# A change to a kernel

A Trainium2 kernel in raw Bass. Each change is traced through the code before it is run; then its result is given, and at the end why.

## The inputs

From the reference program:

~~~python
D_MODEL = 1024
BATCH = 1
SEQ = 512
DEPTH = 2
GRID_W = 64
CTX_LEN = 256
N_EVEN = (DEPTH + 1) // 2
N_ODD = DEPTH // 2
RNN_WIDTH = D_MODEL // 2
LRU_HEADS = 8
LRU_HEAD_DIM = RNN_WIDTH // LRU_HEADS
LRU_CONV = 4
LRU_C = 8.0
LRU_A_MIN = 0.9
LRU_A_MAX = 0.999
HYENA_WIDTH = D_MODEL // 2
HYENA_ORDER = 2
HYENA_SHORT_CONV = 3
FILTER_EMB = 33
FILTER_HIDDEN = 64
HYENA_DECAY_TARGET = 1e-2
HYENA_FAST_PCT = 0.3
HYENA_SLOW_PCT = 1.5
HYENA_SHIFT = 0.05
IN_WIDTH = 2 * RNN_WIDTH + (HYENA_ORDER + 1) * HYENA_WIDTH
CONF_KERNEL = 31
N_EXPERTS = 16
EC_CAPACITY = 2
EXPERT_FF = 1024
N_MOD = 6
EPS = 1e-6
DEPTH_2 = 1
N_MIXERS = 4
MIX_WIDTH = 256
HEAD_DIM = 64
N_HEADS = 4
NORM_EPS = 1e-6
NEG_INF = -1e30
GDN_CONV = 4
GDN_CHUNK = 64
SG_CHUNK = 128
SG_GROUPS = 4
SG_GROUP_DIM = MIX_WIDTH // SG_GROUPS
RWKV_DECAY_RANK = 64
RWKV_A_RANK = 64
RWKV_GN_EPS = 64e-5
RW_WIDTH = 3 * MIX_WIDTH + RWKV_DECAY_RANK + RWKV_A_RANK
NSA_KV_DIM = HEAD_DIM
NSA_CMP_LEN = 32
NSA_SEL_BLOCK = 64
def setup_inputs(seed=0):
    out = dict(first_inputs(seed))
    for name, value in second_inputs(seed + 1).items():
        if name != "x":
            out[name + "_2"] = value
    return out
def setup_inputs(seed=0):
    import zlib
    import numpy as np
    out = dict(_drawn_inputs(seed))
    spreads = {}
    factors = {'conv_a_b': 2.772,
     'lru_br': 51.932,
     'lru_bi': 27.395,
     'conv_b_b': 6.671,
     'filt_freq': 2.904,
     'cf_b1': 8.0,
     'cf_dw_b': 7.293,
     'cf_ln_b': 8.0,
     'cf_b2': 8.0,
     'sg_ln_gain_2': 4.685,
     'sg_ln_bias_2': 32.819,
     'sg_b_s_2': 3.004,
     'rw_w_up_2': 3.293,
     'rw_a0_2': 5.545,
     'rw_k_k_2': 136.26,
     'rw_k_a_2': 3.283,
     'rw_gn_bias_2': 8.0,
     'nsa_cmp_pos_2': 4.99,
     'gdn_norm_2': 2.736,
     'rw_gn_gain_2': 2.978}
    for name, (base, spread) in spreads.items():
        noise = np.random.default_rng([zlib.crc32(name.encode()), seed]).standard_normal(out[name].shape)
        drawn = base * np.exp(spread * noise) if base else spread * noise
        out[name] = jnp.asarray(drawn.astype(out[name].dtype))
    for name, factor in factors.items():
        out[name] = (out[name] * factor).astype(out[name].dtype)
    return out
~~~

## The kernel

This version passes the check below. Parts that the changes do not touch are left out, as marked.

~~~python
import itertools
import math
import numpy as np
import concourse.bass as bass
from concourse import mybir
F32 = mybir.dt.float32
ALU = mybir.AluOpType
ACT = mybir.ActivationFunctionType
AXX = mybir.AxisListType.X
P = 128
T = 512
D = 1024
KD = D // P
NT = T // P
TC = 256
NE = 16
NPAIR = NE // 2
CAP = 2 * T // NE
FF = 1024
# ... lines 20 to 31 left out
NCMP = T // 16 - 1
SLOPES = [2.0 ** (-8.0 * (h + 1) / 4) for h in range(4)]
NRING = 9
# ... lines 35 to 37 left out
HALVES = [slice(0, 64), slice(64, 128)]
# ... lines 39 to 63 left out
def shape_constants():
# ... lines 65 to 95 left out
    put("cdist", cd.reshape(P, -1))
# ... lines 97 to 109 left out
def dft_constants():
# ... lines 111 to 119 left out
    fwd = fwd.reshape(2, P, 2 * T).transpose(1, 0, 2).reshape(P, -1)
    inv = inv.reshape(2 * NT, P, half).transpose(1, 0, 2).reshape(P, -1)
# ... lines 122 to 124 left out
    folded = folded.reshape(2, P, 2 * T).transpose(1, 0, 2).reshape(P, -1)
# ... lines 126 to 133 left out
    win = win.reshape(NT, P, RW).transpose(1, 0, 2).reshape(P, -1)
    return [np.ascontiguousarray(a.astype(np.float32)) for a in (fwd, inv, folded, z.T, win)]
class Kernel:
    def __init__(self, nc, a, known):
        self.nc, self.a, self.known, self.counted = nc, a, known, {}
        self.sems, self.count = {}, {}
# ... lines 140 to 142 left out
        self.X = sb("residual", [P, KD, T])
        self.H = sb("normed", [P, KD, T])
# ... lines 145 to 147 left out
        self.MOD = sb("mods", [P, 2, 48, 2])
# ... lines 149 to 156 left out
        self.bank = [nc.alloc_psum_tensor(f"bank{i}", [P, 512], F32) for i in range(8)]
        self.base = -(-nc.sbuf_base // 32) * 32
    def sem(self, name):
        if name not in self.sems:
            self.sems[name] = self.nc.alloc_semaphore(name)
            self.count[name] = 0
        return self.sems[name]
    def up(self, sem, name=None, step=1):
        s = self.sem(sem)
        self.count[sem] += step
        if name is not None:
            assert name not in self.counted, name
            self.counted[name] = (sem, self.count[sem])
        return s, step
    def at(self, name):
        sem, value = self.known[name] if self.known else ("vector", 1)
        return self.sem(sem), value
    def vec(self, ins, name=None):
        ins.then_inc(*self.up("vector", name))
        self.nc.vector.wait_ge(self.sems["vector"], self.count["vector"])
    def act(self, ins, name=None):
        ins.then_inc(*self.up("scalar", name))
        self.nc.scalar.wait_ge(self.sems["scalar"], self.count["scalar"])
    def mm(self, out, lhsT, rhs, start=True, stop=True):
        return self.nc.tensor.matmul(out, lhsT, rhs, start=start, stop=stop, skip_group_check=True)
    def turn(self, out, in_, n=P):
        return self.nc.tensor.transpose(out, in_, self.con("ident", 0, n, 0, n))
# ... lines 184 to 189 stand in the diff
    def con(self, name, i=0, n=None, p0=0, p1=P):
        o = COFF[name] + i
        return self.C[p0:p1, o:o + (n if n is not None else dict(CONST)[name] - i)]
    def blocks(self, name, i):
# ... lines 194 to 222 left out
def most_of(filler):
    for n in itertools.count():
# ... lines 225 to 227 left out
def strips_tensor(k, name, c, kd, src, b):
    t = k.nc.tensor
    t.wait_ge(*k.at(f"{name}.sq{c}"))
    for g in range(4):
        ins = k.mm(k.bank[b][32 * g:32 * g + 32, 0:P], k.con("ones", 0, 32), src[:, g * P:(g + 1) * P], c == 0, c == kd - 1)
    ins.then_inc(*k.up("tensor", f"{name}.sum{c}"))
def square_scalar(k, name, c, dst, src, ready, scale=1.0):
    k.nc.scalar.wait_ge(*k.at(ready))
    k.act(k.nc.scalar.activation(dst, src, ACT.Square, scale=scale), f"{name}.sq{c}")
# ... lines 237 to 257 left out
def modulated_vector(k, name, norm, b, src, slot, dst):
    v = k.nc.vector
    v.wait_ge(*k.at(f"{norm}.spread"))
    for c in range(KD):
        k.vec(v.scalar_tensor_tensor(out=dst(c), in0=src(c), scalar=k.GA[:, slot, c:c + 1], in1=k.bank[b][:, :],
# ... lines 263 to 275 left out
        k.act(k.nc.scalar.activation(dst(c), dst(c), ACT.Identity, bias=shift(c)), f"{name}.shifted{c}")
def gain_vector(k, slot, norm, off, layer, scale_chunk, r=0):
    v = k.nc.vector
    k.vec(v.tensor_scalar(k.GA[:, slot, :], k.MOD[:, layer, scale_chunk:scale_chunk + 8, r], 1.0, None, ALU.add))
# ... lines 280 to 282 left out
def project_steps(k, name, sources, free=(None, None)):
    p = k.nc.sync
    for i, src in enumerate(sources):
        last = f"{name}.mm{i - 2}" if i >= 2 else free[i]
        if last:
            p.wait_ge(*k.at(last))
        p.dma_start(k.W[:, i % 2, :, :], src).then_inc(*k.up(f"w{i % 2}", f"{name}.w{i}", 16))
        yield
def project_tensor(k, name, n_chunks, rhs, n, behind=None, ready=None):
# ... lines 292 to 322 left out
def pairs_tensor(k, f, name, x, n_pairs, behind, ready=None):
    t = k.nc.tensor
    def product(dst, w, y, start=True):
# ... lines 326 to 380 left out
    def add(x, y, e, done=None):
# ... lines 382 to 407 left out
def dwconv_vector(k, dst, src, n, wname, w0, stride, ntap, lead, bname=None, b0=0, name=None):
    v, last = k.nc.vector, [j for j in range(ntap) if j != lead][-1]
# ... lines 410 to 434 left out
        k.vec(v.scalar_tensor_tensor(out=tmp3, in0=tmp3, scalar=1.0 / d, in1=tmp2, op0=ALU.add, op1=ALU.mult))
    k.vec(v.scalar_tensor_tensor(out=tmp, in0=tmp3, scalar=1.0, in1=tmp, op0=ALU.add, op1=ALU.mult))
    k.vec(v.tensor_scalar(x, x, 0.0, None, ALU.max))
    k.vec(v.scalar_tensor_tensor(out=x, in0=tmp, scalar=2.0, in1=x, op0=ALU.mult, op1=ALU.add), f"{name}.softplus")
# ... lines 439 to 443 left out
ROWS = [(layer, n) for layer in range(2) for n in range(24)]
NEARLY = 4 * KD
def adaln_sync(k, wm, lo, hi, free=()):
    p, slots = k.nc.sync, wm.shape[1]
    for n in range(lo, hi):
        layer, j = ROWS[n]
# ... lines 450 to 453 left out
        src = k.a["w_mod"][layer].rearrange("(k p) c -> k p c", p=P)[j % KD][:, (j // KD) * 2048:(j // KD + 1) * 2048]
        p.dma_start(wm[:, (n - lo) % slots, :], src).then_inc(*k.up(f"wm{lo}_{(n - lo) % slots}", f"ad.w{n}", 16))
# ... lines 456 to 476 left out
        ins = k.turn(k.bank[4 + g % 2][:, j * P:(j + 1) * P], rows[:, j * P:(j + 1) * P])
# ... lines 478 to 492 left out
def mods_vector(k, g):
    v, layer, i = k.nc.vector, g // 3, g % 3
# ... lines 495 to 507 left out
        self.both = at.sb("filt_both", [P, RW])
        self.hid = at.sb("hidden", [P, 2, T])
        self.back = at.sb("hidden_back", [P, T // 2])
# ... lines 511 to 517 left out
class Mixer:
    def __init__(self, k):
        at = Place(k.nc, k.base)
# ... lines 521 to 528 left out
        self.slot = lru.sb("lru_slots", [P, 2, 2, 3, T])
        more = lru.then()
# ... lines 531 to 551 left out
def data_loads(k, m):
# ... lines 553 to 555 left out
    s.dma_start(k.X[:, :, :], a["x_fm"].rearrange("p (k t) -> p k t", k=KD)).then_inc(*k.up("x_in", "x.in", 16))
    s.dma_start(f.folded[:, :, :], a["folded"].rearrange("p (k t) -> p k t", k=2)).then_inc(*k.up("folded", "sp.folded", 16))
def filter_hidden_tensor(k, f, layer):
    t = k.nc.tensor
    t.wait_ge(*k.at(f"sp.w{layer + 1}"))
# ... lines 561 to 602 left out
def taps_tensor(k, f, o):
    t, bank = k.nc.tensor, k.bank
    for n in range(2):
        t.wait_ge(*k.at(f"sp.both{o}"))
        if n == 0 and o == 0:
            t.wait_ge(*k.at("sp.back"))
# ... lines 609 to 621 left out
    t, bank = k.nc.tensor, k.bank
# ... lines 623 to 646 left out
    k.vec(v.scalar_tensor_tensor(out=dst, in0=q, scalar=-c1, in1=dst, op0=ALU.mult, op1=ALU.add))
    k.vec(v.scalar_tensor_tensor(out=dst, in0=q, scalar=-(2 * math.pi - c1), in1=dst, op0=ALU.mult, op1=ALU.add))
    k.vec(v.tensor_scalar(dst, dst, 3.1415925, -3.1415925, ALU.min, ALU.max), name)
def opening_vector(k, m, f):
    v, bank, SPL = k.nc.vector, k.bank, k.SPL
# ... lines 652 to 700 left out
    v, bank, q, parts = k.nc.vector, k.bank, f.q, f.parts
# ... lines 702 to 719 left out
    k.vec(k.nc.vector.scalar_tensor_tensor(out=dst, in0=src, scalar=k.GA[:, slot, c:c + 1], in1=r, op0=ALU.mult, op1=ALU.mult),
          f"{name}.scaled{c}")
# ... lines 722 to 776 left out
def block_tensor(k, n, b, last=None):
    t = k.nc.tensor
    t.wait_ge(*k.at(f"in{n}.w"))
    if last:
        t.wait_ge(*k.at(last))
    for c in range(KD):
        ins = k.mm(k.bank[b][:, :], k.W[:, n % 2, c, :], k.H[:, c, :], c == 0, c == KD - 1)
# ... lines 784 to 790 left out
        ins = k.mm(k.bank[6][:, 0:TC], k.W[:, n % 2, c, :], m.xc[:, c, :], c == 0, c == KD - 1)
# ... lines 792 to 798 left out
    t, bank = k.nc.tensor, k.bank
# ... lines 800 to 807 left out
    s, bank = k.nc.scalar, k.bank
# ... lines 809 to 827 left out
    k.vec(v.scalar_tensor_tensor(out=s, in0=a, scalar=1.0, in1=s, op0=ALU.add, op1=ALU.mult))
    k.vec(v.scalar_tensor_tensor(out=h, in0=a, scalar=1.0, in1=h, op0=ALU.add, op1=ALU.mult))
# ... lines 830 to 847 left out
    t, bank = k.nc.tensor, k.bank
# ... lines 849 to 862 left out
    t, bank = k.nc.tensor, k.bank
# ... lines 864 to 874 left out
    v, bank, kf, sd = k.nc.vector, k.bank, m.kf, m.sd
# ... lines 876 to 887 left out
def hyena_back_tensor(k, m, o):
    t, bank = k.nc.tensor, k.bank
    t.wait_ge(*k.at("hy.idft"))
    t.wait_ge(*k.at(f"hy{o}.product{NT - 1}"))
    for c in range(KR):
# ... lines 893 to 896 left out
        ins.then_inc(*k.up("tensor", f"hy{o}.back{c}"))
def hyena_out_vector(k, m, o, c):
    v, z, b = k.nc.vector, m.pr[:, 8 + c, :], k.bank[c]
    front, back = z[:, 0:T // 2], z[:, T - 1:T // 2 - 1:-1]
    bias = k.vector_of("filt_bias", 4 * o + c)
    v.wait_ge(*k.at(f"hy{o}.back{c}"))
    k.vec(v.scalar_tensor_tensor(out=front, in0=front, scalar=bias, in1=b[:, 0:TC], op0=ALU.mult, op1=ALU.add))
    k.vec(v.scalar_tensor_tensor(out=back, in0=back, scalar=bias, in1=b[:, 0:TC], op0=ALU.mult, op1=ALU.add))
# ... lines 905 to 923 left out
        ins = k.mm(k.bank[4 + i % 4][:, :], out_weights(k, m, i % 3)[:, c, :], m.pr[:, 4 + c, :], c == 0, c == KD - 1)
# ... lines 925 to 948 left out
        k.vec(v.scalar_tensor_tensor(out=k.X[:, i, :], in0=k.bank[4 + i % 4][:, :], scalar=k.MOD[:, 0, 16 + i, 0:1],
                                     in1=k.X[:, i, :], op0=ALU.mult, op1=ALU.add), f"wo.out{i}")
ROWS_BEHIND = (5, 7, 9, 11, 13, 14, 15)
ROWS_WITH = {7: 1, 9: 1, 11: 1, 13: 1, 15: 1, 16: 1, 17: 2, 18: 1}
def mixer0_sync(k, m, experts):
# ... lines 954 to 971 left out
    p.dma_start(k.C[:, NFIRST:], a["consts"][:, NFIRST:]).then_inc(*k.up("consts_more", "consts.more", 16))
# ... lines 973 to 978 left out
    p.dma_start(k.X[:, :, :], a["x_fm"].rearrange("p (k t) -> p k t", k=KD)).then_inc(*k.up("x_in", "x.again", 16))
    out_sync(k, m, experts)
def mixer0_tensor(k, m, experts):
    t = k.nc.tensor
    first = adaln_tensor(k, m.filters.wm, k.cs, 0, KD, k.mrow)
    second = adaln_tensor(k, m.filters.wm, k.cs, KD, 2 * KD, k.mrow)
# ... lines 985 to 1016 left out
    t.wait_ge(*k.at("consts.more"))
    fence(k, "layer0", "tensor")
def mixer0_vector(k, m, experts):
# ... lines 1020 to 1060 left out
    v.wait_ge(*k.at("consts.more"))
# ... lines 1062 to 1065 left out
def mixer0_scalar(k, m):
# ... lines 1067 to 1079 left out
    for c in range(KD):
        square_scalar(k, "e0.n", c, k.H[:, c, :], k.X[:, c, :], f"wo.out{c}")
    s.wait_ge(*k.at("consts.more"))
    fence(k, "layer0", "scalar")
NEARLIER = 4
class Experts:
    def __init__(self, k, layer):
        L, at = f"_{layer}", Place(k.nc, k.base)
        self.layer, self.name = layer, f"e{layer}"
        ring = at.sb("experts" + L, [P, NRING - 2, 4, FF])
# ... lines 1090 to 1096 left out
        self.pt, self.tok = k.R, k.mrow
# ... lines 1098 to 1100 left out
        self.yy = at.sb("y" + L, [P, D])
        self.pm0 = self.yy[:, 0:512].rearrange("p (n e c) -> p n e c", n=NT, e=2)
# ... lines 1103 to 1107 left out
        self.rg = (at if layer else top).sb("router_gain" + L, [P, KD + 1, 32])
        late = Place(k.nc, k.mixed)
        assert at.next <= late.next
        spare = late.sb("spare" + L, [P, 4, FF])
        self.hst = late.sb("hs_t" + L, [P, 2, 4, P])
        assert layer == 0 or late.next <= k.nc.sbuf_usable_end
        self.xs = k.W[:, 1, :, :]
        self.ring = [spare[:, :, :]] + [ring[:, n, :, :] for n in range(NRING - 2)]
# ... lines 1116 to 1134 stand in the diff
        c = slice(2 * h, 2 * h + 2)
        k.nc.sync.dma_start(dst[:, c, :], src[:, c, :]).then_inc(*k.up(f"half{h}{n % 2}", f"{m.name}.w{n}.{h}", 16))
def experts_sync(k, m, first):
    p, last = k.nc.sync, len(m.order)
    for n in range(first, last - 2):
        if n in m.halved:
            for h in range(2):
                p.wait_ge(*k.at(f"{m.name}.begun" if h == 0 else m.used(n - NRING)))
                unit_sync(k, m, n, h)
            continue
# ... lines 1145 to 1159 stand in the diff
    gain_vector(k, 2, "norm2_g", 8 * m.layer, m.layer, 32)
    k.vec(v.memset(m.rg[:, :, :], 0.0))
    k.vec(v.memset(m.rg[:, KD, NE:32], 1.0))
    v.wait_ge(*k.at(f"{m.name}.router"))
    shift = k.MOD[:, m.layer, 24:24 + KD, 0].unsqueeze(2).broadcast_to([P, KD, NE])
# ... lines 1165 to 1168 left out
def route_sums_tensor(k, m, c, squares):
# ... lines 1170 to 1173 left out
    for left, src in ((m.rg[:, c, :], k.X[:, c, :]), (m.rg[:, KD, :], squares)):
        for g in range(4):
            ins = k.mm(b[32 * g:32 * g + 32, 0:P], left, src[:, g * P:(g + 1) * P], c == 0 and src is not squares,
                       c == KD - 1 and src is squares)
    if c == 0:
        ins = k.mm(b[:, P:P + NE], k.con("ones"), m.sh[:, :], False, True)
    ins.then_inc(*k.up("tensor", f"{m.name}.n.sum{c}"))
def route_tensor(k, m):
    t, bank, name = k.nc.tensor, k.bank, m.name
# ... lines 1183 to 1187 left out
        ins = k.turn(bank[2][0:NE, n * P:(n + 1) * P], m.pb[:, n, :])
# ... lines 1189 to 1197 left out
def tokens_tensor(k, m, n):
    t = k.nc.tensor
    for h in range(2):
        if n >= 2:
            t.wait_ge(*k.at(f"{m.name}.ht{n - 2}.{h}"))
        for c in range(4):
            ins = k.turn(k.bank[4 + (2 * n + h) % 4][:, c * P:(c + 1) * P], k.X[:, 4 * h + c, n * P:(n + 1) * P])
        ins.then_inc(*k.up("tensor", f"{m.name}.h_tm{n}.{h}"))
def route_scalar(k, m):
    s, bank, name = k.nc.scalar, k.bank, m.name
# ... lines 1208 to 1212 left out
    for n in range(NT):
# ... lines 1214 to 1217 left out
        s.dma_start(k.a[f"rows{m.layer}"][n * P:(n + 1) * P, :], m.ht[:, n, :]).then_inc(*k.up(f"{name}.rows{n}", f"{name}.kept{n}", 16))
def route_vector(k, m):
    v, bank, name, SM = k.nc.vector, k.bank, m.name, k.SM
# ... lines 1221 to 1232 left out
    k.vec(v.memset(m.pt[:, :], 1.0))
# ... lines 1234 to 1244 left out
    k.vec(v.tensor_tensor_scan(wk[:, 0, :], m.pt[0:NE, :], wk[:, 1, :], 0.0, ALU.mult, ALU.add), f"{name}.ranks")
# ... lines 1246 to 1249 left out
def tell_vector(k, m):
    v = k.nc.vector
    k.vec(v.tensor_tensor_scan(m.tok[:, :], m.pt[:, :], m.pt[:, :], -1.0, ALU.mult, ALU.add))
# ... lines 1253 to 1260 left out
def places_tensor(k, m, i):
    t, b = k.nc.tensor, k.bank[7 if i else 5]
    t.wait_ge(*k.at(f"{m.name}.told" if i < 2 else f"{m.name}.pick{i}"))
    for n in range(NT):
        ins = k.mm(b[:, 0:NE + 1], picked(m, i)[:, n, :, :].rearrange("p e c -> p (e c)"), m.told[:, n, :], n == 0, n == NT - 1)
    ins.then_inc(*k.up("tensor", f"{m.name}.found{i}"))
def places_vector(k, m, i):
# ... lines 1268 to 1272 left out
    for e, r in enumerate(HALVES):
        k.vec(v.tensor_copy(g[r, 1:2], b[r, 2 * i + e:2 * i + e + 1]), f"{m.name}.gate{i}" if e else None)
def give_vector(k, m, i):
    g = m.gate[:, i % 2, :]
    k.vec(k.nc.vector.tensor_scalar(m.pt[:, :], m.tok[:, :], g[:, 0:1], g[:, 1:2], ALU.is_equal, ALU.mult), f"{m.name}.pt{i}")
def fetched(i):
    return i >= NPAIR - NFETCH
def rows_of(m, i):
    return m.ht[:, i - (NPAIR - NFETCH), :]
def rows_pool(k, m):
# ... lines 1283 to 1285 left out
    for i in range(NPAIR - NFETCH, NPAIR):
        g.wait_ge(*k.at(f"{m.name}.place{i}"))
        if i == NPAIR - NFETCH:
            g.wait_ge(*k.at(f"{m.name}.gather{i - 1}.1"))
        g.indirect_dma_start(rows_of(m, i), None, k.a[f"rows{m.layer}"], bass.IndirectOffsetOnAxis(m.place[:, 0:1], 0)).then_inc(
            *k.up(f"{m.name}.fetched{i}", f"{m.name}.xr{i}", 16))
def gather_tensor(k, m, i, h):
    t, b = k.nc.tensor, k.bank[6 + h]
    t.wait_ge(*k.at(f"{m.name}.gate{i}" if i else f"{m.name}.pick0"))
    if fetched(i):
        t.wait_ge(*k.at(f"{m.name}.xr{i}"))
    for c in range(4 * h, 4 * h + 4):
        dst = b[:, (c % 4) * P:(c % 4 + 1) * P]
        if fetched(i):
            ins = k.turn(dst, rows_of(m, i)[:, c * P:(c + 1) * P])
        else:
            for n in range(NT):
                ins = k.mm(dst, m.ht[:, n, c * P:(c + 1) * P], picked(m, i)[:, n, :, :], n == 0, n == NT - 1)
    ins.then_inc(*k.up("tensor", f"{m.name}.gather{i}.{h}"))
def gather_scalar(k, m, i, h):
    k.nc.scalar.wait_ge(*k.at(f"{m.name}.gather{i}.{h}"))
    for c in range(4 * h, 4 * h + 4):
# ... lines 1308 to 1328 stand in the diff
def up_vector(k, m, i, e):
    v = k.nc.vector
    v.wait_ge(*k.at(f"{m.name}.silu{i}.{e}"))
    k.vec(v.tensor_tensor(m.hs[:, e, :], m.hs[:, e, :], k.bank[3 - 2 * e][:, :], ALU.mult), f"{m.name}.hs{i}.{e}")
def hidden_tensor(k, m, i, e):
    t, bank = k.nc.tensor, k.bank
    t.wait_ge(*k.at(f"{m.name}.hs{i}.{e}"))
    for c in range(4):
        ins = k.turn(bank[2 + e][:, c * P:(c + 1) * P], m.hs[:, e, c * P:(c + 1) * P])
    ins.then_inc(*k.up("tensor", f"{m.name}.hidden{i}.{e}"))
# ... lines 1339 to 1389 stand in the diff
        if more:
            gather_tensor(k, m, i + 1, 0)
        hidden_tensor(k, m, i, 1)
        if i:
# ... lines 1394 to 1401 stand in the diff
    route_vector(k, m)
    pick_vector(k, m, 0)
    pick_vector(k, m, 1)
    tell_vector(k, m)
    for i in range(NPAIR):
        if i and i + 1 < NPAIR:
# ... lines 1408 to 1410 left out
        if i + 1 < NPAIR:
# ... lines 1412 to 1422 left out
    scatter_vector(k, m, NPAIR - 1)
    fence(k, m.name, "vector")
def experts_scalar(k, m, behind):
# ... lines 1426 to 1429 left out
    for i in range(NPAIR):
        up_scalar(k, m, i, 0)
        up_scalar(k, m, i, 1)
        hidden_scalar(k, m, i, 0)
        if i + 1 < NPAIR:
            gather_scalar(k, m, i + 1, 0)
# ... lines 1436 to 1446 stand in the diff
    def __init__(self, k):
        at = Place(k.nc, k.base)
        self.wm = at.sb("cf_wmod", [P, 14, 2048])
# ... lines 1450 to 1471 left out
def mixer1_tensor(k, m, experts):
    t, bank = k.nc.tensor, k.bank
    spread_tensor(k, "c0", 2)
    rows = adaln_tensor(k, m.wm, k.cs, NEARLY, len(ROWS), m.rows)
    def means(i):
        if i % 2 and i > 1:
            strips_tensor(k, "cm", i // 2 - 1, KD, m.y[:, i // 2 - 1, :], 3)
    project_tensor(k, "c1", 2 * KD, lambda c: k.H[:, c, :], T, means, "c0.shifted")
    for _ in range(KD):
        next(rows)
    strips_tensor(k, "cm", KD - 1, KD, m.y[:, KD - 1, :], 3)
# ... lines 1483 to 1485 left out
    for c in range(KD):
        strips_tensor(k, "cn", c, KD, k.H[:, c, :], 6)
# ... lines 1488 to 1500 left out
def mixer1_scalar(k, m):
    s = k.nc.scalar
    strips_scalar(k, "c0")
    modulate_scalar(k, "c0", lambda c: k.MOD[:, 1, c, 0:1], lambda c: k.H[:, c, :])
# ... lines 1505 to 1516 left out
    for i in range(1, KD // 2 + 1):
        if i < KD // 2:
            pair_scalar(k, m.fast, "c2", i)
        for c in (2 * i - 2, 2 * i - 1):
            square_scalar(k, "e1.n", c, m.y[:, c, :], k.X[:, c, :], f"c2.out{c}")
    fence(k, "layer1", "scalar")
def mixer1_vector(k, m, experts):
    v, bank, u, gs = k.nc.vector, k.bank, m.u, m.gs
    gain_vector(k, 0, "norm1_g", 8, 1, 8)
    strips_vector(k, "c0", KD, 3)
    modulated_vector(k, "c0", "c0", 2, lambda c: k.X[:, c, :], 0, lambda c: k.H[:, c, :])
# ... lines 1528 to 1570 left out
        at = Place(k.nc, k.base)
# ... lines 1572 to 1587 left out
        self.at, self.til, self.qt, self.aq, self.kh = (d.sb("delta_" + n, [P, 4, T]) for n in ("at", "til", "qt", "aq", "kh"))
        self.bv, self.aak, self.ark, self.vv, self.kv = (d.sb("delta_" + n, [P, 2, T]) for n in ("bv", "aak", "ark", "v", "kv"))
        self.lam = d.sb("delta_lam", [P, 4, NCH])
        self.z3, self.up = self.ys[:, 4, :], self.ys[:, 5, 0:256]
# ... lines 1592 to 1605 left out
        self.pt = n.sb("scores_t", [P, 2, 8 * P])
# ... lines 1607 to 1622 left out
    t, H = k.nc.tensor, k.H
    def product(dst, w, x, start=True):
# ... lines 1625 to 1680 left out
    v, H, ft, early = k.nc.vector, k.H, m.ft, early_vector(k, m)
# ... lines 1682 to 1733 left out
        k.vec(v.scalar_tensor_tensor(out=y, in0=lw, scalar=k.vector_of("rw_mu_2", c), in1=y, op0=ALU.mult, op1=ALU.add),
              f"rw.mixed{c}")
# ... lines 1736 to 1761 left out
ORDER = [NPROJ + 8 * q + m for m in range(KD) for q in range(4)]
# ... lines 1763 to 1765 left out
class Gates:
    def __init__(self, k, m):
        PJ = m.pj
# ... lines 1769 to 1798 left out
        ins = k.mm(b[:, :], w[:, c, :], k.H[:, c, :], c == 0, c == KD - 1)
# ... lines 1800 to 1804 left out
    t, H, a, b = k.nc.tensor, k.H, k.bank[3], k.bank[7]
    w0, w1 = g.w[i % 2][:, 0, :, :], g.w[i % 2][:, 1, :, :]
    def product(dst, w, x, start=True):
# ... lines 1808 to 1928 left out
    v, H, t = k.nc.vector, k.H, g.t
# ... lines 1930 to 1947 left out
def masked(k, dst, ps, mask, name=None):
# ... lines 1949 to 1951 left out
def head_sums_tensor(k, name, after, src, b):
    k.nc.tensor.wait_ge(*k.at(after))
    k.mm(k.bank[b][:, :], k.con("blk1"), src).then_inc(*k.up("tensor", name))
# ... lines 1955 to 1959 left out
        ins = k.mm(k.bank[b][32 * g:32 * g + 32, 0:P], m.heads[:, 32 * i:32 * i + 32], src[:, g * P:(g + 1) * P], i == 0, last)
# ... lines 1961 to 1977 left out
def head_square_scalar(k, name, after, dst, src, scale=1.0):
    k.nc.scalar.wait_ge(*k.at(after))
    k.act(k.nc.scalar.activation(dst, src, ACT.Square, scale=scale), name)
# ... lines 1981 to 1983 left out
    k.vec(v.scalar_tensor_tensor(out=x, in0=k.bank[b][:, :], scalar=-1.0 / HD, in1=x, op0=ALU.mult, op1=ALU.add),
          f"{name}.centred{i}")
# ... lines 1986 to 1988 left out
    k.vec(v.scalar_tensor_tensor(out=x, in0=x, scalar=gain, in1=k.bank[b][:, :], op0=ALU.mult, op1=ALU.mult), f"{name}.scaled{i}")
# ... lines 1990 to 1995 left out
def to_rows_tensor(k, name, b, src, dst=HALVES):
# ... lines 1997 to 2008 left out
    t, bank, PJ, SL = k.nc.tensor, k.bank, m.pj, m.sl
# ... lines 2010 to 2064 left out
def gdn_prepare_vector(k, m):
    v, bank, PJ, SL, SM = k.nc.vector, k.bank, m.pj, m.sl, k.SM
# ... lines 2067 to 2079 left out
    for p in range(2):
# ... lines 2081 to 2094 left out
        k.vec(v.scalar_tensor_tensor(out=m.til[:, p, :], in0=key, scalar=-1.0, in1=B, op0=ALU.mult, op1=ALU.mult))
# ... lines 2096 to 2101 left out
        v.wait_ge(*k.at(f"gp{p}.kk"))
        k.vec(v.tensor_tensor(E, bank[0][:, :], DD, ALU.mult))
        k.vec(v.scalar_tensor_tensor(out=E, in0=E, scalar=-1.0, in1=BB, op0=ALU.mult, op1=ALU.mult))
# ... lines 2105 to 2138 left out
def rwkv_prepare_tensor(k, m):
    t, bank, PJ = k.nc.tensor, k.bank, m.pj
    aa, kk, e = k.mrow[:, :], m.z3[:, :], k.R[:, :]
# ... lines 2142 to 2174 left out
    s, bank, PJ = k.nc.scalar, k.bank, m.pj
# ... lines 2176 to 2201 left out
def rwkv_prepare_vector(k, m):
    v, bank, PJ = k.nc.vector, k.bank, m.pj
    lw, L, aa, kk, e = PJ[:, 12, :], PJ[:, 13, :], k.mrow[:, :], m.z3[:, :], k.R[:, :]
# ... lines 2205 to 2293 left out
class Deltas:
    def __init__(self, k, m):
        PJ = m.pj
# ... lines 2297 to 2300 left out
def products_tensor(k, *products):
    last = {}
    for n in range(NCH):
        c = slice(n * CH, (n + 1) * CH)
        for name, b, left, right, change in products:
            for r, o in zip(HALVES, OTHERS if change else HALVES):
                last[name] = k.mm(k.bank[b][o, c], left[r, c], right[r, c])
            if n == NCH - 1:
                last[name].then_inc(*k.up("tensor", name))
# ... lines 2310 to 2521 left out
UNITS = [(n // 2, n % 2, 2 * (n % 3)) for n in range(2 * NT)]
# ... lines 2523 to 2563 left out
def keys_vector(k, m):
    v, bank, PJ = k.nc.vector, k.bank, m.pj
    KC, KS, KW = (PJ[:, NKV + i, :] for i in range(3))
# ... lines 2567 to 2575 left out
    for n in range(NT):
        b = bank[NBANKS[n]]
        k.vec(v.tensor_copy(m.vs[:, n, :, :], b[:, 0:256].rearrange("p (q c) -> p q c", q=2)[:, :, 64:128]))
        src = b[:, 320:332].rearrange("p (h b) -> p h b", b=3)
# ... lines 2580 to 2584 left out
    for h in range(2):
        src = KC[:, 16 * h:16 * h + 16 * NCMP].rearrange("p (n j) -> p j n", j=16)
# ... lines 2587 to 2643 left out
def attention_tensor(k, m, filler):
    last = len(UNITS) - 1
# ... lines 2646 to 2653 left out
    for n in range(1, last + 1):
        if n == last:
            k.nc.tensor.wait_ge(*k.at("mg.w0"))
            k.nc.tensor.wait_ge(*k.at(f"at{last}.biased1.2"))
# ... lines 2658 to 2702 left out
def attention_vector(k, m, filler):
    last = len(UNITS) - 1
# ... lines 2705 to 2726 left out
def turned_weights_scalar(k, m, n):
# ... lines 2728 to 2730 left out
    for e in range(2):
        bb, pt = (k.bank[4 + 2 * e], k.bank[5 + 2 * e]), m.pt[:, e, :]
# ... lines 2733 to 2788 left out
def second_sync(k, m):
# ... lines 2790 to 2795 left out
    last = f"gates.mm{len(ORDER) - 1}"
# ... lines 2797 to 2829 left out
def second_scalar(k, m):
# ... lines 2831 to 2854 left out
    for i in range(KD // 2):
        if i:
            pair_scalar(k, m.fast, "w3", i)
            for c in (2 * i - 2, 2 * i - 1):
                square_scalar(k, "n3", c, k.H[:, c, :], k.X[:, c, :], f"w3.out{c}")
    for c in (KD - 2, KD - 1):
        square_scalar(k, "n3", c, k.H[:, c, :], k.X[:, c, :], f"w3.out{c}")
# ... lines 2862 to 2872 left out
def two_sums_tensor(k, e, c):
    t = k.nc.tensor
    t.wait_ge(*k.at(f"n1.sq{c}"))
    for g in range(4):
        ins = k.mm(k.bank[3][32 * g:32 * g + 32, 0:P], e.rg[:, c, :], k.H[:, c, g * P:(g + 1) * P], c == 0, c == KD - 1)
    ins.then_inc(*k.up("tensor", f"n1.sum{c}"))
def two_norms_vector(k):
# ... lines 2880 to 2887 left out
    for c in range(KD):
        k.vec(v.scalar_tensor_tensor(out=k.H[:, c, :], in0=k.X[:, c, :], scalar=k.GA[:, 3, c:c + 1], in1=bank[5][:, :],
                                     op0=ALU.mult, op1=ALU.mult), f"n2.out{c}")
def small_vector(k, m):
# ... lines 2892 to 2895 left out
    for c in range(KD):
        k.vec(v.scalar_tensor_tensor(out=k.X[:, c, :], in0=k.X[:, c, :], scalar=k.vector_of("final_g", c), in1=bank[4][:, :],
                                     op0=ALU.mult, op1=ALU.mult))
def second_vector(k, m):
# ... lines 2900 to 2926 left out
    for c in range(KD):
        k.vec(v.scalar_tensor_tensor(out=k.X[:, c, :], in0=k.X[:, c, :], scalar=k.vector_of("final_gain_2", c), in1=bank[2][:, :],
                                     op0=ALU.mult, op1=ALU.mult), f"n3.out{c}")
def build(nc, a, known):
    k = Kernel(nc, a, known)
    nc.sync.dma_start(k.V[:, :], a["vecs"]).then_inc(*k.up("vecs", "vecs", 16))
    mixer0, experts0, mixer1, experts1, second = Mixer(k), Experts(k, 0), Conformer(k), Experts(k, 1), Second(k)
    mixer0_vector(k, mixer0, experts0)
    experts_vector(k, experts0)
    mixer1_vector(k, mixer1, experts1)
    experts_vector(k, experts1, lambda: two_weights_vector(k, experts1))
    second_vector(k, second)
    mixer0_scalar(k, mixer0)
    experts_scalar(k, experts0, lambda c, ready: square_scalar(k, "c0", c, k.H[:, c, :], k.X[:, c, :], ready))
    mixer1_scalar(k, mixer1)
    experts_scalar(k, experts1, lambda c, ready: square_scalar(k, "n1", c, k.H[:, c, :], k.X[:, c, :], ready))
# ... lines 2943 to 2955 stand in the diff
        rows_pool(k, m)
    p, out = nc.sync, a["out"].rearrange("p (k t) -> p k t", k=KD)
    mixer0_sync(k, mixer0, experts0)
# ... lines 2959 to 2961 left out
    mixer1_sync(k, mixer1, experts1)
    fence(k, "layer1", "sync")
    experts_sync(k, experts1, 5)
    p.wait_ge(*k.at(f"{experts1.name}.slots"))
    p.dma_start(k.W[:, 0, :, 0:96], a["w_small"].rearrange("p (k c) -> p k c", c=96)).then_inc(*k.up("w0", "ws", 16))
    fence(k, experts1.name, "sync")
    second_sync(k, second)
    for c in range(KD):
        p.wait_ge(*k.at(f"n3.out{c}"))
        p.dma_start(out[:, c, :], k.X[:, c, :]).then_inc(*k.up("out", f"stored{c}", 16))
    p.wait_ge(*k.at(f"stored{KD - 1}"))
    return k.counted
def columns(x):
    return np.ascontiguousarray(x).reshape(-1, P).T
def weight_blocks(w):
    k, n = w.shape
    return np.ascontiguousarray(w.reshape(k // P, P, n // P, P).transpose(2, 1, 0, 3).reshape(n // P, P, -1))
def feature_major(x):
    t, d = x.shape
    return np.ascontiguousarray(x.T.reshape(d // P, P, t).transpose(1, 0, 2).reshape(P, -1))
def arrange(inp):
    A = {k: np.asarray(x) for k, x in inp.items()}
    vecs = np.zeros((P, NVEC), np.float32)
    for name, w in VEC:
        o = VOFF[name]
        if name in ("filt_freq0", "filt_freq1"):
            vecs[:FHID, o] = A["filt_freq"][0, int(name[-1])]
        elif name in ("filt_b1", "filt_b2"):
            vecs[:FHID, o] = A[name][0]
        elif name in ("gdn_a_log_2", "gdn_dt_bias_2"):
            vecs[:4, o] = A[name][0]
        elif name == "gdn_norm_2":
            vecs[:64, o] = A[name][0]
            vecs[64:, o] = A[name][0]
        else:
            vecs[:, o:o + w] = columns(A[name])
# ... lines 2998 to 3000 left out
    f["x_fm"] = feature_major(A["x"][0])
    f["ctx_fm"] = feature_major(A["ctx"][0])
    f["w_mod"] = A["w_mod"]
    f["w_in"] = weight_blocks(A["w_in"][0])
    lw = np.stack([A["lru_wr"][0], A["lru_wi"][0]], 2).reshape(2, 4, 2, 2, 64, 64)
    f["lru_w"] = np.ascontiguousarray(lw.transpose(2, 4, 0, 1, 3, 5).reshape(2, 64, 16, 64))
    f["filt_w1"], f["filt_w2"], f["filt_w3"], f["filt_b3"] = (A["filt_w1"][0], A["filt_w2"][0], A["filt_w3"][0],
                                                             A["filt_b3"][0:1])
# ... lines 3009 to 3015 stand in the diff
    f["w_in_2"] = weight_blocks(w2[:, cols])
    small = np.zeros((D, 96), np.float32)
    small[:, 0:4], small[:, 32:36], small[:, 64:76] = w2[:, 768:772], w2[:, 772:776], w2[:, 3592:3604]
    f["w_small"] = np.ascontiguousarray(small.reshape(KD, P, 96).transpose(1, 0, 2).reshape(P, -1))
    f["rw_up"] = np.concatenate([A["rw_w_up_2"][0], A["rw_a_up_2"][0]], 0)
    f["sg_w"] = np.ascontiguousarray(A["sg_w_s_2"][0].transpose(2, 0, 1).reshape(P, -1))
    f["sg_b"] = A["sg_b_s_2"][0].reshape(1, -1)
    f["cmp_w1"] = np.ascontiguousarray(A["nsa_cmp_w1_2"][0].reshape(2, 32, 64, 64).transpose(0, 2, 1, 3).reshape(P, -1))
    f["cmp_w2"] = A["nsa_cmp_w2_2"][0].reshape(P, 64)
    f["cmp_pos"] = np.ascontiguousarray(A["nsa_cmp_pos_2"][0].transpose(0, 2, 1).reshape(P, 32))
    f["w_branch"] = weight_blocks(A["w_branch_2"][0].reshape(D, D))
    return {k: np.ascontiguousarray(x) for k, x in f.items()}
def program(make, shapes):
    known, nc = {}, None
    for _ in range(2):
# ... lines 3031 to 3033 left out
        for layer in range(2):
            a[f"rows{layer}"] = nc.dram_tensor(f"token_rows{layer}", (T, D), F32, kind="Internal").ap()
        a["out"] = nc.dram_tensor("out_0", (P, KD * T), F32, kind="ExternalOutput").ap()
        counted = build(nc, a, known)
        assert not known or known == counted
        known = counted
    return nc
def kernel(**inputs):
# ... lines 3042 to 3046 left out
    out = r.results[0]["out_0"].reshape(P, KD, T)
    return np.ascontiguousarray(out.transpose(2, 1, 0).reshape(1, T, D))
~~~

## The check

Each version is built for the chip and then run in the instruction-level simulator with its race detector on. The run must end, and the outputs must be finite and agree with the reference within bounds. A version can fail by a data race, a semaphore race, a deadlock, NaN or inf, wrong values, a read of memory that it has not written, or a refusal by the build. The simulator fills memory that was never written with NaN and refuses most reads of bytes that still belong to an earlier tile.

## Change 1, to the kernel above

~~~diff
--- before.py
+++ after.py
@@ -184,6 +184,8 @@
     def here(self, name, engine):
         self.sem(engine)
         self.counted[f"{name}.{engine}"] = (engine, self.count[engine])
+    def here_as(self, name, sem):
+        self.counted[name] = (sem, self.count[sem])
     def vector_of(self, name, i=0, n=1, parts=P):
         o = VOFF[name] + i
         return self.V[0:parts, o:o + n]
@@ -1116,19 +1118,23 @@
         self.ring += [k.H[:, :, :].rearrange("p (k c) t -> p k (c t)", k=4)]
         self.hs = k.SQ
         up = [(i, q, e, j) for i in range(NPAIR) for e in range(2) for j in range(2) for q in (1, 3)]
-        down = [(i, 2, e, j) for i in range(NPAIR) for j in range(2) for e in range(2)]
+        down = [(i, 2, f, j) for i in range(NPAIR) for f in range(2) for j in range(2)]
         self.order = sorted(up + down, key=lambda x: x[0])
         self.unit = {x: n for n, x in enumerate(self.order)}
         self.halved = (NRING, len(self.order) - 2, len(self.order) - 1)
     def used(self, n):
         i, q, e, j = self.order[n]
-        return f"{self.name}.down{i}.{j}" if q == 2 else f"{self.name}.up{i}.{e}.{j}.{q}"
+        return f"{self.name}.down{i}.{e}.{j}" if q == 2 else f"{self.name}.up{i}.{e}.{j}.{q}"
 def router_sync(k, m):
     k.nc.sync.dma_start(m.rt[:, :, :], k.a["router"][m.layer].rearrange("p (k e) -> p k e", k=KD)).then_inc(
         *k.up("router", f"{m.name}.router", 16))
 def unit_sync(k, m, n, h=None):
     i, q, e, j = m.order[n]
-    src, dst = k.a[f"exp_w{q}"][m.layer].rearrange("e j p (k f) -> e j p k f", k=4)[2 * i + e, j], m.ring[n % NRING]
+    dst = m.ring[n % NRING]
+    if q == 2:
+        src = k.a["exp_w2"][m.layer].rearrange("i f j p (k c) -> i f j p k c", k=4)[i, e, j]
+    else:
+        src = k.a[f"exp_w{q}"][m.layer].rearrange("e j p (k f) -> e j p k f", k=4)[2 * i + e, j]
     if h is None:
         k.nc.sync.dma_start(dst, src).then_inc(*k.up(f"ring{n % NRING}", f"{m.name}.w{n}", 16))
     else:
@@ -1145,15 +1151,16 @@
         if n >= NRING:
             p.wait_ge(*k.at(m.used(n - NRING)))
         unit_sync(k, m, n)
-    p.wait_ge(*k.at(m.used(last - 1 - NRING)))
     for h in range(2):
         for n in (last - 2, last - 1):
+            if h == 0:
+                p.wait_ge(*k.at(m.used(n - NRING)))
             unit_sync(k, m, n, h)
-def landed(k, m, n, c):
+def landed(k, m, n, halves=range(2)):
     if n in m.halved:
-        if c % 2 == 0:
-            k.nc.tensor.wait_ge(*k.at(f"{m.name}.w{n}.{c // 2}"))
-    elif c == 0:
+        for h in halves:
+            k.nc.tensor.wait_ge(*k.at(f"{m.name}.w{n}.{h}"))
+    else:
         k.nc.tensor.wait_ge(*k.at(f"{m.name}.w{n}"))
 def router_vector(k, m):
     v = k.nc.vector
@@ -1308,21 +1315,23 @@
         k.act(k.nc.scalar.activation(m.xs[:, c, :], k.bank[6 + h][:, (c % 4) * P:(c % 4 + 1) * P], ACT.Identity,
                                      bias=k.MOD[:, m.layer, 24 + c, 0:1], scale=k.GA[:, 2, c:c + 1]),
               f"{m.name}.xs{i}.{h}" if c % 4 == 3 else None)
-def up_tensor(k, m, i, e):
+def up_tensor(k, m, i, e, between=None):
     t = k.nc.tensor
     for j in range(2):
         if e == 0:
             t.wait_ge(*k.at(f"{m.name}.xs{i}.{j}"))
         for q, w in ((0, 1), (1, 3)):
             n = m.unit[i, w, e, j]
+            landed(k, m, n)
             for c in range(4):
-                landed(k, m, n, c)
                 for f in range(2):
                     ins = k.mm(k.bank[2 - 2 * e + q][HALVES[f], :], m.xs[:, 4 * j + c, 64 * e:64 * e + 64],
                                m.ring[n % NRING][:, c, 512 * f:512 * f + 512], j + c == 0, j == 1 and c == 3)
                 if n == 0 and c == 1:
                     ins.then_inc(*k.up("tensor", f"{m.name}.begun"))
             ins.then_inc(*k.up("tensor", m.used(n)))
+            if between and j == q == 0:
+                between()
 def up_scalar(k, m, i, e):
     k.nc.scalar.wait_ge(*k.at(m.used(m.unit[i, 3, e, 1])))
     k.act(k.nc.scalar.activation(m.hs[:, e, :], k.bank[2 - 2 * e][:, :], ACT.Silu), f"{m.name}.silu{i}.{e}")
@@ -1339,51 +1348,67 @@
 def hidden_scalar(k, m, i, e):
     k.nc.scalar.wait_ge(*k.at(f"{m.name}.hidden{i}.{e}"))
     k.act(k.nc.scalar.copy(m.hst[:, e, :, :], fm3(k.bank[2 + e][:, :], 4)), f"{m.name}.hst{i}.{e}")
-def scatter_tensor(k, m, i, chunks=range(KD), behind=None):
-    t = k.nc.tensor
-    t.wait_ge(*k.at(f"{m.name}.yy{i}.1"))
+def scatter_bank(k, i, c):
+    return k.bank[4 + c % (4 if i == NPAIR - 1 else 2)]
+def scatter_tensor(k, m, i, chunks=range(KD)):
+    t, back = k.nc.tensor, 4 if i == NPAIR - 1 else 2
     t.wait_ge(*k.at(f"{m.name}.pt{i}"))
     for c in chunks:
-        if c >= 2:
-            t.wait_ge(*k.at(f"{m.name}.add{i}.{c - 2}"))
-        k.mm(k.bank[4 + c % 2][:, :], m.yy[:, c * P:(c + 1) * P], m.pt[:, :]).then_inc(*k.up("tensor", f"{m.name}.scatter{i}.{c}"))
-        if behind:
-            behind(c)
+        t.wait_ge(*k.at(f"{m.name}.yy{i}.{c}"))
+        if c >= back:
+            t.wait_ge(*k.at(f"{m.name}.add{i}.{c - back}"))
+        k.mm(scatter_bank(k, i, c)[:, :], m.yy[:, c * P:(c + 1) * P], m.pt[:, :]).then_inc(
+            *k.up("tensor", f"{m.name}.scatter{i}.{c}"))
 def scatter_vector(k, m, i, chunks=range(KD)):
     v = k.nc.vector
     for c in chunks:
         v.wait_ge(*k.at(f"{m.name}.scatter{i}.{c}"))
-        k.vec(v.scalar_tensor_tensor(out=k.X[:, c, :], in0=k.bank[4 + c % 2][:, :], scalar=k.MOD[:, m.layer, 40 + c, 0:1],
+        k.vec(v.scalar_tensor_tensor(out=k.X[:, c, :], in0=scatter_bank(k, i, c)[:, :], scalar=k.MOD[:, m.layer, 40 + c, 0:1],
                                      in1=k.X[:, c, :], op0=ALU.mult, op1=ALU.add), f"{m.name}.add{i}.{c}")
-def down_tensor(k, m, i):
-    t = k.nc.tensor
-    t.wait_ge(*k.at(f"{m.name}.hst{i}.1"))
-    for j in range(2):
-        slot = [m.unit[i, 2, e, j] for e in range(2)]
-        for c in range(4):
-            for e in range(2):
-                landed(k, m, slot[e], c)
-            kk = 4 * j + c
-            for f in range(2):
-                for e in range(2):
-                    ins = k.mm(k.bank[f][HALVES[e], :], m.hst[:, e, kk % 4, 64 * (kk // 4):64 * (kk // 4) + 64],
-                               m.ring[slot[e] % NRING][:, c, 512 * f:512 * f + 512], kk == 0, kk == 7)
-        ins.then_inc(*k.up("tensor", f"{m.name}.down{i}.{j}"))
+def down_weights(m, n):
+    return m.ring[n % NRING].rearrange("p k c -> p (k c)").rearrange("p (g c e t) -> p g c e t", g=2, c=4, e=2)
+def down_tensor(k, m, i, f, j):
+    n = m.unit[i, 2, f, j]
+    w = down_weights(m, n)
+    landed(k, m, n)
+    for c in range(4):
+        for e in range(2):
+            ins = k.mm(k.bank[f][HALVES[e], :].rearrange("p (g t) -> p g t", g=2), m.hst[:, e, c, 64 * j:64 * j + 64],
+                       w[:, :, c, e, :], j + c == 0, j == 1 and c == 3)
+    ins.then_inc(*k.up("tensor", m.used(n)))
+def down_part_tensor(k, m, i, f, j, g):
+    n = m.unit[i, 2, f, j]
+    w = down_weights(m, n)
+    landed(k, m, n, (g,))
+    for c in range(4):
+        for e in range(2):
+            ins = k.mm(k.bank[1 + g][HALVES[e], 0:256], m.hst[:, e, c, 64 * j:64 * j + 64],
+                       w[:, g, c, e, :], j + c == 0, j == 1 and c == 3)
+    ins.then_inc(*k.up("tensor", f"{m.name}.down{i}.{f}.{j}.{g}"))
+def down_scalar(k, m, i, f):
+    k.nc.scalar.wait_ge(*k.at(f"{m.name}.down{i}.{f}.1"))
+    k.act(k.nc.scalar.copy(m.yy[:, 512 * f:512 * f + 512], k.bank[f][:, :]))
+    for c in range(4 * f, 4 * f + 4):
+        k.here_as(f"{m.name}.yy{i}.{c}", "scalar")
+def down_part_scalar(k, m, i, f, g):
+    o = 512 * f + 256 * g
+    k.nc.scalar.wait_ge(*k.at(f"{m.name}.down{i}.{f}.1.{g}"))
+    k.act(k.nc.scalar.copy(m.yy[:, o:o + 256], k.bank[1 + g][:, 0:256]))
+    for c in range(o // P, o // P + 2):
+        k.here_as(f"{m.name}.yy{i}.{c}", "scalar")
 def experts_tensor(k, m, behind):
     t, bank = k.nc.tensor, k.bank
     route_tensor(k, m)
     gather_tensor(k, m, 0, 0)
-    gather_tensor(k, m, 0, 1)
+    places_tensor(k, m, 0)
     for i in range(NPAIR):
         more = i + 1 < NPAIR
-        up_tensor(k, m, i, 0)
+        up_tensor(k, m, i, 0, None if i else lambda: gather_tensor(k, m, 0, 1))
         if more:
             places_tensor(k, m, i + 1)
         if i:
             scatter_tensor(k, m, i - 1, range(4))
         up_tensor(k, m, i, 1)
-        if i == 0:
-            places_tensor(k, m, 0)
         hidden_tensor(k, m, i, 0)
         if i:
             scatter_tensor(k, m, i - 1, range(4, 6))
@@ -1394,8 +1419,25 @@
             scatter_tensor(k, m, i - 1, range(6, KD))
         if more:
             gather_tensor(k, m, i + 1, 1)
-        down_tensor(k, m, i)
-    scatter_tensor(k, m, NPAIR - 1, behind=behind)
+        t.wait_ge(*k.at(f"{m.name}.hst{i}.1"))
+        for f in range(2 if more else 1):
+            for j in range(2):
+                down_tensor(k, m, i, f, j)
+    down_part_tensor(k, m, i, 1, 0, 0)
+    scatter_tensor(k, m, i, range(4))
+    down_part_tensor(k, m, i, 1, 1, 0)
+    behind(0)
+    behind(1)
+    down_part_tensor(k, m, i, 1, 0, 1)
+    scatter_tensor(k, m, i, range(4, 6))
+    behind(2)
+    behind(3)
+    down_part_tensor(k, m, i, 1, 1, 1)
+    behind(4)
+    behind(5)
+    scatter_tensor(k, m, i, range(6, KD))
+    behind(6)
+    behind(7)
     fence(k, m.name, "tensor")
 def experts_vector(k, m, ahead=None):
     v = k.nc.vector
@@ -1436,11 +1478,14 @@
         hidden_scalar(k, m, i, 1)
         if i + 1 < NPAIR:
             gather_scalar(k, m, i + 1, 1)
-        s.wait_ge(*k.at(f"{m.name}.down{i}.1"))
-        for f in range(2):
-            k.act(s.copy(m.yy[:, 512 * f:512 * f + 512], k.bank[f][:, :]), f"{m.name}.yy{i}.{f}")
+        if i + 1 < NPAIR:
+            down_scalar(k, m, i, 0)
+            down_scalar(k, m, i, 1)
     root_table_scalar(k)
+    down_scalar(k, m, i, 0)
     for c in range(KD):
+        if c in (2, 4):
+            down_part_scalar(k, m, i, 1, c // 2 - 1)
         behind(c, f"{m.name}.add{NPAIR - 1}.{c}")
     fence(k, m.name, "scalar")
 class Conformer:
@@ -2943,13 +2988,11 @@
     second_scalar(k, second)
     mixer0_tensor(k, mixer0, experts0)
     def first_sums(c):
-        for i in (c - 2,) if 2 <= c < KD - 1 else (KD - 3, KD - 2, KD - 1) if c == KD - 1 else ():
-            strips_tensor(k, "c0", i, KD, k.H[:, i, :], 3)
+        strips_tensor(k, "c0", c, KD, k.H[:, c, :], 3)
     experts_tensor(k, experts0, first_sums)
     mixer1_tensor(k, mixer1, experts1)
     def both_sums(c):
-        for i in (c - 2,) if 2 <= c < KD - 1 else (KD - 3, KD - 2, KD - 1) if c == KD - 1 else ():
-            two_sums_tensor(k, experts1, i)
+        two_sums_tensor(k, experts1, c)
     experts_tensor(k, experts1, both_sums)
     second_tensor(k, second)
     for m in (experts0, experts1):
@@ -3009,7 +3052,9 @@
     for n in ("w_out", "cf_w1", "cf_w2", "w_out_2"):
         f[n] = weight_blocks(A[n][0])
     f["router"] = np.ascontiguousarray(A["router"].reshape(2, KD, P, NE).transpose(0, 2, 1, 3).reshape(2, P, -1))
-    for n in ("exp_w1", "exp_w3", "exp_w2"):
+    f["exp_w2"] = A["exp_w2"].reshape(2, NPAIR, 2, 2, 4, P, 2, 2, 256).transpose(0, 1, 6, 3, 5, 7, 4, 2, 8).reshape(
+        2, NPAIR, 2, 2, P, 4 * FF)
+    for n in ("exp_w1", "exp_w3"):
         f[n] = A[n].reshape(2, NE, 2, 4, P, FF).transpose(0, 1, 2, 4, 3, 5).reshape(2, NE, 2, P, 4 * FF)
     w2 = A["w_in_2"][0]
     cols = np.r_[0:768, 776:3592, 3604:7956]
~~~

### Trace

1. The hunks, in diff order.
- `here_as`: files a name at the current count of a semaphore, with no increment.
- `down` order and `used`: the last two indices become output half f and contraction half j; names become `down{i}.{f}.{j}`.
- `unit_sync`: W2 source indexed `[i, f, j]`; same ring slots.
- `experts_sync`/`landed`: waits for the last two units; `landed` takes halves.
- `up_tensor`: `landed` hoisted, `between` hook.
- Scatter, down and part functions: PSUM banks 0, 1, 2, 4 to 7, and `yy`.
- `experts_tensor`: `places_tensor(0)` and `gather_tensor(0, 1)` move; new tail.
- `experts_scalar`: new copies of `yy`; tail interleaved with `behind`.
- `first_sums`, `both_sums`: sum c is issued directly, bank 3.
- `arrange`: new `exp_w2` layout.

2. Unit numbers. Each pair has 8 up units and then 4 down units, 96 in all. Pair 0 down is 8 to 11. Pair 7 is up 84 to 91 and down 92 (f0 j0), 93 (f0 j1), 94 (f1 j0), 95 (f1 j1). `halved` is (9, 94, 95), so the two tail halves are exactly the units that `down_part_tensor` reads. Unit 9 is read by `down_tensor(0, 0, 1)`, whose `landed` waits for both halves. Slot 0's early half still waits for `begun`, attached at c == 1 of unit 0, when k rows 0 and 1 have been read.

3. Ring reuse. Unit 94 (slot 4) waits for `used(85)` and unit 95 (slot 5) for `used(86)`, both at h == 0; the h == 1 DMAs follow on the same issuing engine. Every down unit of pairs 0 to 6 increments under `m.used(n)`. The largest awaited number is 86, so units 94 and 95 need no such name. Semaphore `half01` serves units 9 and 95, but unit 95 is issued after `used(86)`, far behind the consumption of unit 9.

4. Is the W2 layout right? Host axes are layer, i, e, j, c, p, f, g, t with sizes 2, 8, 2, 2, 4, 128, 2, 2, 256. The transpose (0,1,6,3,5,7,4,2,8) gives layer, i, f, j, p, g, c, e, t. `down_weights` splits 4096 into g=2, c=4, e=2, t=256. Half g occupies 2048 elements, which is k rows 2g and 2g+1, the slice that the half DMA loads. The stationary operand `hst[:, e, c, 64*j:...]` is hidden row 512j+128c+p, as formerly through kk. Output column is 512f+256g+t. Values match. The moving operand is 2 by 256 elements in steps along the partition, 512 outputs, one bank: legal.

5. Accumulation. `j + c == 0` starts each half of partitions. The Trainium skill's PSUM page says a start clears bits over the bank in the written quadrants; e = 0 and e = 1 occupy different quadrants, so neither clears the other. In the tail, bank 1 holds g = 0 and bank 2 holds g = 1, each with one open group in each half of partitions. Scatter matmuls between them go to banks 4 to 7 and sums to bank 3. Nothing is wiped.

6. Are tail banks free? Bank 2 was last read by `hidden_scalar(7, 0)` and bank 3 by `hidden_scalar(7, 1)`; tensor waits for `hst7.1`, and scalar waits after each act, so both are done. Bank 1 was read by `up_vector(7, 1)`, and `hidden_tensor(7, 1)` waited for `hs7.1`. Banks 6 and 7 were read by `gather_scalar(7, ·)`, awaited as `xs7.0` and `xs7.1`. Banks 4 and 5 rely on `pt7`: rewriting the single `pt` needs scatter 6 finished, with the adds ahead of it on vector, whose lines are left out. That reliance is carried by the same wait before and after.

7. Opening. `gather_tensor(0, 1)` runs after unit 0 and writes bank 7; scalar then writes `xs` chunks 4 to 7 while tensor reads chunks 0 to 3. The j = 1 trip waits for `xs0.1`. `places_tensor(1)` writes bank 7 after that wait. `places_tensor(0)` writes bank 5 after `told`. Bank 5 held tokens n = 2, h = 1; the ht copies had to be ordered before the two original back-to-back gathers, whose only printed waits are `pick0`, so that read is ordered here also. `told` needs no later tensor work.

8. Tail deadlock? Tensor's scatter 0 to 3 needs `yy7.0` to `yy7.3`, from `down_scalar(7, 0)`, which needs `down7.0.1`, already issued. Tensor issues part (1, g0) before `behind(0)`. Scalar squares 0 and 1, then at c == 2 copies g0, giving `yy7.4` and `yy7.5`. Tensor issues part (0, g1), scatters 4 and 5 behind adds 0 and 1, and sums 2 and 3. Part (1, g1) precedes `behind(4)`; scalar's c == 4 copy waits for it. Scatters 6 and 7 have `yy7.6`, `yy7.7` and adds 2, 3. The chain runs out.

9. `yy` rewriting. `down_scalar(i, ·)` waits for `down{i}.f.1`, behind all scatters of i-1 in tensor order. `pm0` in `yy[:, 0:512]` was read by gather 0 and places 0, also earlier. H as ring slot 8 was last used by unit 89, an up unit, before any add of pair 7, so the squares are safe.

10. Does bank 1 stay protected in the steady loop? The former scatter waited for `yy{i}.1`, the second whole copy. Now `scatter_tensor(i, range(4))` waits for `yy{i}.0` to `yy{i}.3`, which covers only bank 0. `up_tensor(i+1, 1)` then writes banks 0 and 1, and the copy of bank 1 is named `yy{i}.4` onward, awaited later. A direct wait is missing.

11. An indirect order may exist. Scatter c = 2 waits for `add{i}.0`, on vector. If vector runs `up_vector(i+1, 0)` before that add, it has waited for `silu{i+1}.0`, which scalar issues after `down_scalar(i, 1)` and its completion wait. That orders the bank 1 read before tensor's write. The vector loop's deciding lines are left out. The tensor and scalar loops both put e = 0 work first, which is consistent with that order but does not prove it.

12. Sums. `strips_tensor` and `two_sums_tensor` each wait for their own sq name and write bank 3, free by step 6. c runs 0 to 7 in order, so start and stop hold.

13. Weighing. Layout, counts, ring, tail and opening all close. The riskiest new access is the write to bank 1 in `up_tensor(i+1, 1)` against scalar's copy, closed through `add{i}.0` and `silu{i+1}.0` if vector multiplies e = 0 before scattering. No printed line breaks it. The forecast is a pass, with a race on bank 1 as the alternative.

Verdict before the run: it passes the check (chance of passing: 76 in 100).

### Result

The version passed the check. It also gave the right result on a Trainium2 chip.

## Why change 1 passed

A near version failed with a data race:

~~~text
PsumBankConflict: PSUM bank conflict (core 0): Activation READ(bank1) and the earlier PE WRITE(bank1) both use PSUM bank 1, partitions 0-31, and nothing orders them: the earlier instruction is PE instruction #1873 and engine Activation is only synchronized with PE instructions through #1862.
Prior Instruction I-8891 :  PE Matmult out=[dt.float32@bank1_set+256:[[512, 64], [1, 256]]] in=[dt.float32@experts_0_75_set+14848:[[28672, 128], [1, 256]], dt.float32@hs_t_0_90_set+128:[[1024, 128], [1, 64]]] start_tensor_calc=False stop_tensor_calc=False tile_size=(128, 64) tile_position=(0, 0) 
[cut]
~~~

From that version to this one:

~~~diff
--- before.py
+++ after.py
@@ -1383,5 +1383,5 @@
     for c in range(4):
         for e in range(2):
-            ins = k.mm(k.bank[f][HALVES[e], 256 * g:256 * g + 256], m.hst[:, e, c, 64 * j:64 * j + 64],
+            ins = k.mm(k.bank[1 + g][HALVES[e], 0:256], m.hst[:, e, c, 64 * j:64 * j + 64],
                        w[:, g, c, e, :], j + c == 0, j == 1 and c == 3)
     ins.then_inc(*k.up("tensor", f"{m.name}.down{i}.{f}.{j}.{g}"))
@@ -1394,5 +1394,5 @@
     o = 512 * f + 256 * g
     k.nc.scalar.wait_ge(*k.at(f"{m.name}.down{i}.{f}.1.{g}"))
-    k.act(k.nc.scalar.copy(m.yy[:, o:o + 256], k.bank[f][:, 256 * g:256 * g + 256]))
+    k.act(k.nc.scalar.copy(m.yy[:, o:o + 256], k.bank[1 + g][:, 0:256]))
     for c in range(o // P, o // P + 2):
         k.here_as(f"{m.name}.yy{i}.{c}", "scalar")
~~~

The easiest place to break is the last pair's tail. Scalar evacuates output half 1 in two quarters while tensor still computes. In `down_part_scalar` the g = 0 copy waits only for `down{i}.{f}.1.{g}`. Nothing holds tensor until that copy ends before it starts part g = 1.

`k.bank[1 + g][HALVES[e], 0:256]` keeps this right: g = 0 is in bank 1, g = 1 in bank 2. `down_part_scalar` reads with the same index.

The near version put g = 1 in columns 256 to 511 of `k.bank[f]`, which is bank 1, beside the columns being read. The message names the write: `bank1_set+256`, `hs_t` offset 128, so j = 0, c = 1, e = 0, the third matmul of that part. After the last matmul of the g = 0 group come `behind(0)` and `behind(1)`, 4 matmuls each: 8 + 3 = 11, and 1862 + 11 = 1873. Ring offset 14848 = 3 · 4096 + 2560 fits unit 94 in slot 4, g = 1.

The deciding rule is in the message and in the Trainium skill's PSUM page: two engines on one bank and quadrant collide even at disjoint columns. Bank 2 is free, since tensor waited for `hst{i}.1`, which follows the scalar read of it.

The trace in hindsight. The forecast was right. Steps 5 and 6 come nearest to deciding it: they record "bank 1 holds g = 0 and bank 2 holds g = 1" and show bank 2 free. Step 5 uses the split only for accumulation bits. No step asks what scalar reads in bank 1 while tensor computes part g = 1, the conflict that the split prevents.

Step 13 calls the steady-loop bank 1 write the riskiest access. Its order, in step 11, rests on vector lines left out, as do the `pt7` part of step 6 and parts of step 7. The simulator's pass settles that bank 1 is ordered in the run, but not by which chain.

To carry over. When a PSUM result is split so that one engine evacuates a part while tensor computes the next, check that the parts lie in different banks or that a wait separates them; disjoint columns of one bank and quadrant still conflict.
